# A change to a kernel

A Trainium2 kernel in Tile. Each change is traced through the code before it is run; then its result is given, and at the end why.

## The inputs

From the reference program:

~~~python
D_MODEL = 1024
BATCH = 1
SEQ = 512
DEPTH = 2
HALF = D_MODEL // 2
HGRN_HEADS = 4
HGRN_DIM = HALF // HGRN_HEADS
HGRN_CHUNK = 64
FOX_HEADS = 8
FOX_DIM = HALF // FOX_HEADS
LRU_WIDTH = HALF
LRU_BLOCKS = 8
LRU_BLOCK_DIM = LRU_WIDTH // LRU_BLOCKS
LRU_C = 8.0
CONV_WIDTH = 4
SB_HEADS = 8
SB_DIM = HALF // SB_HEADS
Q_BLOCK = 128
D_FF = -(-8 * D_MODEL // (3 * 256)) * 256
N_EVEN = (DEPTH + 1) // 2
N_ODD = DEPTH // 2
ALPHA = (2 * DEPTH) ** 0.25
BETA = (8 * DEPTH) ** -0.25
EVEN_IN = 7 * HALF + FOX_HEADS
ODD_IN = 2 * LRU_WIDTH + 3 * HALF
EPS = 1e-5
kernel_name = 'hybrid_hgrn2_fox_rglru_stickbreaking'
_drawn_inputs = setup_inputs
def setup_inputs(seed: int = 0) -> dict:
    key = jax.random.key(seed)
    ks = jax.random.split(key, 24)
    f32 = jnp.float32
    nrm = lambda k, shp, s: jax.random.normal(k, shp, f32) * s
    x = jax.random.normal(ks[0], (BATCH, SEQ, D_MODEL), f32)
    ev_w_in = nrm(ks[1], (N_EVEN, D_MODEL, EVEN_IN), D_MODEL ** -0.5)
    ev_fox_bf = 1.0 + nrm(ks[2], (N_EVEN, FOX_HEADS), 0.1)
    hgrn_lb = nrm(ks[3], (DEPTH + 1, HALF), 0.1)
    ev_hgrn_norm_g = 1.0 + nrm(ks[4], (N_EVEN, HGRN_DIM), 0.02)
    ev_w_out = nrm(ks[5], (N_EVEN, D_MODEL, D_MODEL), BETA * D_MODEL ** -0.5)
    od_w_in = nrm(ks[6], (N_ODD, D_MODEL, ODD_IN), D_MODEL ** -0.5)
    od_conv_w = nrm(ks[7], (N_ODD, CONV_WIDTH, LRU_WIDTH), CONV_WIDTH ** -0.5)
    od_conv_b = nrm(ks[8], (N_ODD, LRU_WIDTH), 0.02)
    od_gate_a_w = nrm(ks[9], (N_ODD, LRU_BLOCKS, LRU_BLOCK_DIM, LRU_BLOCK_DIM), LRU_BLOCK_DIM ** -0.5)
    od_gate_a_b = nrm(ks[10], (N_ODD, LRU_WIDTH), 0.02)
    od_gate_x_w = nrm(ks[11], (N_ODD, LRU_BLOCKS, LRU_BLOCK_DIM, LRU_BLOCK_DIM), LRU_BLOCK_DIM ** -0.5)
    od_gate_x_b = nrm(ks[12], (N_ODD, LRU_WIDTH), 0.02)
    a_c = jax.random.uniform(ks[13], (N_ODD, LRU_WIDTH), f32, 0.9, 0.999) ** (1.0 / LRU_C)
    od_lru_lambda = jnp.log(a_c) - jnp.log1p(-a_c)
    od_w_out = nrm(ks[14], (N_ODD, D_MODEL, D_MODEL), BETA * D_MODEL ** -0.5)
    ffn_w13 = nrm(ks[15], (DEPTH, D_MODEL, 2 * D_FF), D_MODEL ** -0.5)
    ffn_w2 = nrm(ks[16], (DEPTH, D_FF, D_MODEL), BETA * D_FF ** -0.5)
    ln_g = 1.0 + nrm(ks[17], (DEPTH, 2, D_MODEL), 0.02)
    ln_b = nrm(ks[18], (DEPTH, 2, D_MODEL), 0.02)
    return {'x': x, 'ev_w_in': ev_w_in, 'ev_fox_bf': ev_fox_bf, 'hgrn_lb': hgrn_lb,
            'ev_hgrn_norm_g': ev_hgrn_norm_g, 'ev_w_out': ev_w_out, 'od_w_in': od_w_in,
            'od_conv_w': od_conv_w, 'od_conv_b': od_conv_b, 'od_gate_a_w': od_gate_a_w,
            'od_gate_a_b': od_gate_a_b, 'od_gate_x_w': od_gate_x_w, 'od_gate_x_b': od_gate_x_b,
            'od_lru_lambda': od_lru_lambda, 'od_w_out': od_w_out, 'ffn_w13': ffn_w13,
            'ffn_w2': ffn_w2, 'ln_g': ln_g, 'ln_b': ln_b}
def setup_inputs(seed=0):
    import zlib
    import numpy as np
    out = dict(_drawn_inputs(seed))
    spreads = {}
    factors = {'ev_fox_bf': 64.0,
     'hgrn_lb': 6.913,
     'ev_hgrn_norm_g': 28.056,
     'od_conv_b': 3.891,
     'od_gate_a_b': 64.0,
     'od_gate_x_b': 64.0}
    for name, (base, spread) in spreads.items():
        noise = np.random.default_rng([zlib.crc32(name.encode()), seed]).standard_normal(out[name].shape)
        drawn = base * np.exp(spread * noise) if base else spread * noise
        out[name] = __import__('jax').numpy.asarray(drawn.astype(out[name].dtype))
    for name, factor in factors.items():
        out[name] = (out[name] * factor).astype(out[name].dtype)
    return out
~~~

## The kernel

This version passes the check below.

~~~python
from contextlib import ExitStack
import concourse.bass as bass
import concourse.tile as tile
from concourse import mybir
from concourse._compat import with_exitstack
F32 = mybir.dt.float32
F32R = mybir.dt.float32r
BF16 = mybir.dt.bfloat16
U8 = mybir.dt.uint8
AF = mybir.ActivationFunctionType
ALU = mybir.AluOpType
AX = mybir.AxisListType
P = 128
T = 512
D = 1024
NTB = T // P
NKB = D // P
NFB = 22
EPS = 1e-5
EXP_MAX = 41.0
ALPHA = 4.0 ** 0.25
LEVELS = (64, 32, 16, 8, 4, 2, 1)
C_LB = 0
C_NG = 12
C_BF = 13
C_LOSEL = 14
C_CW = 16
C_CB = 32
C_BA = 36
C_BX = 40
C_LAM = 44
NPP = 48
S_IA, S_FA, S_QA, S_GA, S_VB, S_QB, S_KB, S_WO0 = 0, 4, 8, 12, 16, 20, 24, 28
S_FFN0 = 36
FFN_CHUNKS = 2 * NFB + NFB
S_XR = S_FFN0 + FFN_CHUNKS
S_GR, S_QD, S_KD, S_VD, S_WO1 = S_XR + 4, S_XR + 8, S_XR + 12, S_XR + 16, S_XR + 20
S_FFN1 = S_XR + 28
NCHUNK = S_FFN1 + FFN_CHUNKS
BANKS = {"g": 2, "s": 2, "sc": 1, "ho": 1, "pt": 1, "po": 1}
EARLY = (S_IA, S_IA + 1, S_IA + 2, S_IA + 3)
W2_PARTS = (((0, 8), (8, 16), (16, 18), (18, 22)), ((0, 8), (8, 16), (16, 22)))
H2 = T // 2
class Trunk:
    def __init__(self, tc, ctx, ins, out):
        self.tc, self.nc, self.out = tc, tc.nc, out
        self.ins = ins
        self.cp = ctx.enter_context(tc.tile_pool(name="cp", bufs=1))
        tile_ = lambda n, shape, dt=F32: setattr(self, n, self.cp.tile(shape, dt, name=n))
        tile_("par", [P, NPP])
        tile_("fill", [P, 320])
        for n in ("one", "eps", "nhalf"):
            tile_(n, [P, 1])
        for n in ("lb", "oml", "sp4"):
            tile_(n, [P, 4])
        tile_("ident", [P, P])
        for n in ("identb", "foxmask", "sbmask"):
            tile_(n, [P, P], BF16)
        self.sm = ctx.enter_context(tc.tile_pool(name="sm", bufs=1))
        self.bp = ctx.enter_context(tc.tile_pool(name="bp", bufs=1))
        self.sb = ctx.enter_context(tc.tile_pool(name="sb", bufs=1))
        self.ph = None
        self.pp = ctx.enter_context(tc.tile_pool(name="pp", bufs=1, space=bass.MemoryType.PSUM))
        self.n = 0
        self.hp = 1
    def nm(self, s):
        self.n += 1
        return f"{s}_{self.n}"
    def newest(self):
        return self.nc.cur_bb.bb.instructions[-1]
    def behind(self, ins, other):
        self.tc.add_manual_dep(ins, other.name, mybir.DependencyInfo(
            mybir.DependencyClass.NoSync, mybir.DependencyReason.DATA), reason="behind")
    def phase(self, name, **slots):
        self.slots = slots
        return self.tc.tile_pool(name=name, bufs=1)
    def t2k(self, s, shape=None, dt=F32, tag="t"):
        return self.ph.tile(shape or [P, T], dt, tag=tag, bufs=self.slots[tag], name=self.nm(s))
    def small(self, s, shape):
        return self.sm.tile(shape, F32, tag="sm", bufs=16, name=self.nm(s))
    def act(self, s):
        return self.sb.tile([P, T], F32R, tag="act", bufs=16, name=self.nm(s))
    def bank(self, tag, s="ps"):
        return self.pp.tile([P, T], F32, tag=tag, bufs=BANKS[tag], name=self.nm(s))
    def setup(self):
        nc, ins = self.nc, self.ins
        cp = self.cp
        nc.scalar.preload_act_table_set("natural_log_exp_and_others")
        bp = self.bp
        self.xh = bp.tile([P, NKB, T], F32R, name="xh")
        self.xl = bp.tile([P, NKB, T], F32R, name="xl")
        self.xt = bp.tile([P, NTB, D], F32, name="xt")
        self.start()
        nc.scalar.dma_start(self.par, ins["par"])
        nc.gpsimd.memset(self.one, 1.0)
        nc.gpsimd.memset(self.eps, EPS)
        nc.gpsimd.memset(self.nhalf, -0.5)
        self.setup_lb()
    def start(self):
        nc = self.nc
        warm = self.sb.tile([P, T], BF16, tag="gb", bufs=1, name="warm")
        nc.vector.memset(warm, 0.0)
        wp = self.bank("s", "warm")
        for _ in range(9):
            nc.tensor.matmul(wp, warm[:, 0:P], warm, start=True, stop=True)
        xs = self.xt.rearrange("p b (k t) -> p (b k) t", t=T)
        ws = []
        for idx in (S_FA, S_QA):
            ws.append((self.sb.tile([P, D], F32, tag="ws", bufs=2, name=self.nm("ws")),
                       self.sb.tile([P, D], F32R, tag="wh", bufs=5, name=self.nm("wh")),
                       self.sb.tile([P, D], F32R, tag="wl", bufs=5, name=self.nm("wl")), idx))
        third = [self.sb.tile([P, T], F32, tag="act", bufs=16, name=self.nm("ws")) for _ in range(2)]
        ws.append((None, self.sb.tile([P, D], F32R, tag="wh", bufs=5, name=self.nm("wh")),
                   self.sb.tile([P, D], F32R, tag="wl", bufs=5, name=self.nm("wl")), S_GA))
        cuts = (0, 1, 2, 4, 8)
        for n, (k0, k1) in enumerate(zip(cuts, cuts[1:])):
            c = slice(k0 * P, k1 * P)
            half = slice(k0 % 4 * P, (k1 - 1) % 4 * P + P)
            sts = [ws[0][0][:, c], ws[1][0][:, c], third[k0 // 4][:, half]]
            nc.sync.dma_start(xs[:, k0, :], self.ins["xT"][:, k0, :])
            for i, st in enumerate(sts):
                (nc.scalar if i and not n else nc.sync).dma_start(st, self.ins["wst"][ws[i][3]][:, c])
            for kb in range(k0 + 1, k1):
                nc.sync.dma_start(xs[:, kb, :], self.ins["xT"][:, kb, :])
            self.put(sts[0], ws[0][1][:, c], ws[0][2][:, c])
            self.put(xs[:, k0, :], self.xh[:, k0, :], self.xl[:, k0, :])
            for i in (1, 2):
                self.put(sts[i], ws[i][1][:, c], ws[i][2][:, c])
            for kb in range(k0 + 1, k1):
                self.put(xs[:, kb, :], self.xh[:, kb, :], self.xl[:, kb, :])
        self.first = [self.bank("ggs"[i], "pj") for i in range(3)]
        for kb in range(NKB):
            k = slice(kb * P, (kb + 1) * P)
            for (st, hi, lo, idx), ps in zip(ws, self.first):
                self.mm3(ps, hi[:, k], lo[:, k], self.xh[:, kb, :], self.xl[:, kb, :], kb == 0, kb == NKB - 1)
    def setup0(self):
        nc, ins, ph = self.nc, self.ins, self.ph
        self.c16 = ph.tile([16, T], F32R, name="c16")
        self.q2 = [ph.tile([P, T], F32R, name=f"q2{e}") for e in range(2)]
        self.k2 = [ph.tile([P, T], F32R, name=f"k2{e}") for e in range(2)]
        for e in range(2):
            o = slice(64 - 64 * e, P - 64 * e)
            nc.gpsimd.memset(self.q2[e][o].bitcast(F32), 0.0)
            nc.gpsimd.memset(self.q2[e][o.start:o.start + 2].bitcast(F32), 1.0)
            nc.gpsimd.memset(self.k2[e][o].bitcast(F32), 0.0)
        self.cmean = self.odd.tile([P, P], F32, name="cmean")
        nc.gpsimd.memset(self.cmean, 1.0 / P)
        self.ones = self.odd.tile([P, P], F32, name="ones")
        nc.gpsimd.memset(self.ones, 1.0)
    def constants(self):
        nc, ins, ph, cp = self.nc, self.ins, self.ph, self.cp
        cst = self.sb.tile([P, 3, P], F32, tag="gb", bufs=1, name="cst")
        nc.sync.dma_start(cst, ins["cst"])
        cp_ = nc.gpsimd.tensor_copy
        cp_(self.ident, cst[:, 0, :])
        cp_(self.identb, cst[:, 0, :])
        cp_(self.foxmask, cst[:, 1, :])
        cp_(self.sbmask, cst[:, 2, :])
        self.lvl = self.odd.tile([P, len(LEVELS), 64], U8, name="lvl")
        lst = self.t2k("lst", [P, len(LEVELS), 64], tag="E")
        nc.sync.dma_start(lst, ins["lvl"])
        nc.gpsimd.tensor_copy(self.lvl, lst)
    def setup_lb(self):
        nc, cp = self.nc, self.cp
        lbv = self.par[:, C_LB:C_LB + 12].rearrange("p (h r) -> p h r", r=3)
        mx = self.small("mx", [P, 4])
        nc.vector.tensor_reduce(mx, lbv, axis=AX.X, op=ALU.max)
        d = self.small("d", [P, 4, 3])
        nc.vector.tensor_tensor(d, lbv, mx.unsqueeze(2).to_broadcast([P, 4, 3]), ALU.subtract)
        e = self.small("e", [P, 4, 3])
        nc.scalar.activation(e, d, AF.Exp)
        s = self.small("s", [P, 4])
        nc.vector.tensor_reduce(s, e, axis=AX.X, op=ALU.add)
        r = self.small("r", [P, 4])
        nc.vector.reciprocal(r, s)
        nc.vector.tensor_tensor(self.lb, e[:, :, 0], r, ALU.mult)
        q = self.small("q", [P, 4])
        nc.vector.tensor_tensor(q, e[:, :, 1], e[:, :, 2], ALU.add)
        nc.vector.tensor_tensor(self.oml, q, r, ALU.mult)
    def weights_early(self, idx):
        nc = self.nc
        hi, lo = [self.sb.tile([P, D], F32R, tag=n, bufs=5, name=self.nm(n)) for n in ("wh", "wl")]
        for i in range(2):
            c = slice(i * T, (i + 1) * T)
            st = self.sb.tile([P, T], F32, tag="act", bufs=16, name=self.nm("ws"))
            nc.sync.dma_start(st, self.ins["wst"][idx][:, c])
            self.put(st, hi[:, c], lo[:, c])
        return hi, lo
    def weights(self, idx, ahead=False):
        nc = self.nc
        if idx in EARLY:
            return self.weights_early(idx)
        st = self.sb.tile([P, D], F32, tag="ws", bufs=2, name=self.nm("ws"))
        nc.sync.dma_start(st, self.ins["wst"][idx])
        self.wdma = self.newest()
        if ahead:
            hi, lo = [self.t2k(n, [P, D], F32R, n) for n in ("wah", "wal")]
        else:
            hi, lo = [self.sb.tile([P, D], F32R, tag=n, bufs=5, name=self.nm(n)) for n in ("wh", "wl")]
        with self.tc.high_priority(offset=self.hp):
            nc.scalar.copy(hi, st)
            nc.vector.tensor_tensor(lo, st,     hi.bitcast(F32), ALU.subtract)
        return hi, lo
    def put(self, dst, hi, lo):
        self.nc.scalar.copy(hi, dst)
        self.nc.vector.tensor_tensor(lo, dst, hi.bitcast(F32), ALU.subtract)
    def mm3(self, ps, ah, al, bh, bl, first, last, **kw):
        mm = self.nc.tensor.matmul
        mm(ps, ah, bh, start=first, stop=False, **kw)
        mm(ps, ah, bl, start=False, stop=False, **kw)
        mm(ps, al, bh, start=False, stop=last, **kw)
    def gemm_ws(self, w, ps, c0=0, c1=T):
        hi, lo = w
        for kb in range(NKB):
            k = slice(kb * P, (kb + 1) * P)
            self.mm3(ps[:, c0:c1], hi[:, k], lo[:, k], self.xh[:, kb, c0:c1], self.xl[:, kb, c0:c1],
                     kb == 0, kb == NKB - 1)
    def proj(self, idx):
        w = self.weights(idx)
        ps = self.bank("g", "pj")
        self.gemm_ws(w, ps)
        return ps
    def proj_halves(self, ws):
        pss = [self.bank("ggss"[i], "pj") for i in range(4)]
        for c in (0, 256):
            for w, ps in zip(ws, pss):
                self.gemm_ws(w, ps, c, c + 256)
        return pss
    def proj_tok(self, idx, sink):
        ws = [self.weights(idx + j) for j in range(4)]
        for tb in range(NTB):
            t = slice(tb * P, (tb + 1) * P)
            ps = self.bank("g", "pv")
            for kb in range(NKB):
                hi, lo = ws[kb // 2]
                c = slice((kb % 2) * T, (kb % 2) * T + T)
                self.mm3(ps, self.xh[:, kb, t], self.xl[:, kb, t], hi[:, c], lo[:, c], kb == 0, kb == NKB - 1)
            sink(tb, ps)
    def values(self, idx):
        v = [self.t2k("v", tag="v") for _ in range(NTB)]
        self.proj_tok(idx, lambda tb, ps: self.nc.scalar.copy(v[tb], ps))
        return v
    def ln_params(self, i):
        nc = self.nc
        gb = self.sb.tile([P, 2, D], F32, tag="gb", bufs=1, name=self.nm("gb"))
        for j in range(2):
            nc.sync.dma_start(gb[:, j, :], self.ins["lnp"][i, j:j + 1, :].to_broadcast([P, D]))
        return gb
    def ln(self, tb, gb, last, st):
        nc = self.nc
        y = self.xt[:, tb, :]
        mv = self.small("mv", [P, 2])
        nc.vector.bn_aggr(mv, st)
        ve = self.small("ve", [P, 1])
        nc.vector.tensor_scalar(ve, mv[:, 1:2], EPS, None, ALU.add)
        rs = self.small("rs", [P, 1])
        nc.gpsimd.tensor_tensor(rs, ve, self.nhalf, ALU.pow)
        for h in range(2):
            c = slice(h * T, (h + 1) * T)
            nc.vector.scalar_tensor_tensor(y[:, c], y[:, c], mv[:, 0:1], gb[:, 0, c], ALU.subtract, ALU.mult)
            nc.vector.scalar_tensor_tensor(y[:, c], y[:, c], rs, gb[:, 1, c], ALU.mult, ALU.add)
            self.lnlast = self.newest()
            if last:
                (nc.scalar if h else nc.sync).dma_start(self.out[tb * P:(tb + 1) * P, c], y[:, c])
                continue
            ps = self.bank(("pt", "po")[h], "tr")
            for j in range(4):
                nc.tensor.transpose(ps[:, j * P:(j + 1) * P], y[:, h * T + j * P:h * T + (j + 1) * P], self.ident)
            o = (slice(None), slice(4 * h, 4 * h + 4), slice(tb * P, (tb + 1) * P))
            pv = ps.rearrange("p (j t) -> p j t", t=P)
            nc.scalar.copy(self.xh[o], pv)
            nc.vector.tensor_tensor(self.xl[o], pv, self.xh[o].bitcast(F32), ALU.subtract)
    def add_res(self, tb, h, ps, first, op=ALU.add):
        y = self.xt[:, tb, h * T:(h + 1) * T]
        if first:
            self.nc.vector.scalar_tensor_tensor(y, y, ALPHA, ps, ALU.mult, op)
        else:
            self.nc.vector.tensor_tensor(y, y, ps, op)
    def out_rows(self, acts, base, lnidx=None, nxt=None, fin=False):
        n = len(acts)
        ws = [None, None]
        def piece(tb, h):
            t = slice(tb * P, (tb + 1) * P)
            ps = self.bank("g", "po")
            for kb, (ah, al) in enumerate(acts):
                hi, lo = ws[h][kb // 2]
                c = slice((kb % 2) * T, (kb % 2) * T + T)
                self.mm3(ps, ah[:, t], al[:, t], hi[:, c], lo[:, c], kb == 0, kb == n - 1)
            self.add_res(tb, h, ps, lnidx is None)
        def load(h):
            ws[h] = [self.weights(base + h * (n // 2) + j, fin and h * (n // 2) + j >= 4) for j in range(n // 2)]
        if lnidx is None:
            for h in range(2):
                load(h)
                for tb in range(NTB):
                    piece(tb, h)
            return
        load(0)
        load(1)
        gb = self.ln_params(lnidx)
        wa = []
        if nxt:
            wa += [self.weights(nxt + i, True) for i in range(2)]
        for tb in range(NTB):
            st = self.small("st", [P, 2, 6])
            for h in range(2):
                piece(tb, h)
                self.nc.vector.bn_stats(st[:, h, :], self.xt[:, tb, h * T:(h + 1) * T])
            self.ln(tb, gb, fin, st)
            if nxt and tb == 1:
                with self.tc.issue_after(self.lnlast):
                    wa += [self.weights(nxt + i, True) for i in range(2, 4)]
        return wa
    def out_stream(self, acts, base, first):
        n = len(acts)
        for h in range(2):
            pss = [self.bank((("g", "g", "s", "s"), ("sc", "ho", "pt", "po"))[h][i], "po") for i in range(NTB)]
            for j in range(n // 2):
                hi, lo = self.weights(base + h * (n // 2) + j)
                for i in range(2):
                    kb = 2 * j + i
                    ah, al = acts[kb]
                    c = slice(i * T, (i + 1) * T)
                    for tb in range(NTB):
                        t = slice(tb * P, (tb + 1) * P)
                        self.mm3(pss[tb], ah[:, t], al[:, t], hi[:, c], lo[:, c], kb == 0, kb == n - 1)
            for tb in range(NTB):
                self.add_res(tb, h, pss[tb], first)
    def fm(self, tag):
        if tag == "act":
            return self.sb.tile([P, 2, H2], F32R, tag="act", bufs=16, name=self.nm("fm"))
        return self.t2k("fm", [P, 2, H2], F32R, "fm")
    def put2(self, src):
        hi, lo = self.fm("act"), self.fm("fm")
        self.put(src, hi, lo)
        return hi, lo
    def forms(self, s):
        nc = self.nc
        q = s.rearrange("p a (h t) -> p (a h) t", t=H2)
        uv = self.put2(q[:, 0:4:2, :])
        d = self.t2k("d", [P, 2, H2], tag="d")
        nc.vector.tensor_tensor(d, q[:, 0:4:3, :], q[:, 1:2, :].to_broadcast([P, 2, H2]), ALU.subtract)
        dd = self.put2(d)
        v1 = self.fm("act")
        self.put(q[:, 3, :], v1[:, 0, :], v1[:, 1, :])
        nc.vector.scalar_tensor_tensor(q[:, 1, :], d[:, 0, :], -1.0, q[:, 3, :], ALU.mult, ALU.subtract)
        nc.vector.scalar_tensor_tensor(q[:, 0, :], q[:, 1, :], -1.0, q[:, 2, :], ALU.mult, ALU.subtract)
        ee = self.put2(q[:, 0:2, :])
        at = lambda p, i: (p[0][:, i, :], p[1][:, i, :])
        return {"u0": at(uv, 0), "v0": at(uv, 1), "u0-u1": at(dd, 0), "v1-u1": at(dd, 1),
                "s4": at(ee, 0), "s2": at(ee, 1), "v1": (v1[:, 0, :], v1[:, 1, :])}
    def products7(self, fs, base, first):
        nc = self.nc
        n = len(fs)
        seen = set()
        def load(dst, j, k, c, add=False):
            src = self.ins["wst"][base + (k - 1) * n + 2 * c + j - 1]
            if add:
                nc.gpsimd.dma_start(dst, src, accum_op=ALU.add)
            else:
                nc.sync.dma_start(dst, src)
        def split(st):
            hi, lo = [self.sb.tile([P, D], F32R, tag=t, bufs=5, name=self.nm(t)) for t in ("wh", "wl")]
            with self.tc.high_priority(offset=self.hp):
                self.put(st, hi, lo)
            return hi, lo
        def held(tag, j):
            ts = [self.t2k("w" + tag, [P, D], tag=tag) for _ in range(n // 2)]
            for c, t in enumerate(ts):
                load(t, j, j, c)
            return ts
        def plain(j, k):
            ws = []
            for c in range(n // 2):
                st = self.sb.tile([P, D], F32, tag="ws", bufs=2, name=self.nm("ws"))
                load(st, j, k, c)
                ws.append(split(st))
            return ws
        def summed(ts, nxt=None):
            ws = []
            for c, t in enumerate(ts):
                ws.append(split(t))
                if nxt:
                    load(t, *nxt, c, True)
            return ws
        def product(ws, name, ps, start=False, stop=False):
            for m, f in enumerate(fs):
                (hi, lo), (ah, al) = ws[m // 2], f[name]
                c = slice(m % 2 * T, m % 2 * T + T)
                for b in range(2):
                    t = slice(b * P, (b + 1) * P)
                    self.mm3(ps[b], ah[:, t], al[:, t], hi[:, c], lo[:, c], start and m == 0, stop and m == n - 1,
                             skip_group_check=True)
        def result(i, k, ps, op):
            for b in range(2):
                self.add_res(2 * (i - 1) + b, k - 1, ps[b], first and (i, k) not in seen, op)
            seen.add((i, k))
        a = [self.bank(t, "fa") for t in ("sc", "ho")]
        c = [self.bank(t, "fc") for t in ("pt", "po")]
        x, y = held("wah", 1), held("wal", 2)
        product(summed(x, (1, 2)), "u0", a, True)
        result(1, 1, a, ALU.add)
        product(summed(x, (2, 2)), "v1-u1", c, True)
        result(2, 2, c, ALU.subtract)
        product(summed(x, (2, 1)), "s2", a)
        result(1, 2, a, ALU.subtract)
        product(summed(y, (1, 2)), "s4", c, stop=True)
        result(1, 2, c, ALU.subtract)
        product(summed(y), "u0-u1", a)
        result(2, 2, a, ALU.subtract)
        d = [self.bank("s", "fd") for _ in range(2)]
        product(plain(2, 1), "v0", d, True, True)
        result(1, 1, d, ALU.add)
        product(summed(x), "v1", a, stop=True)
        result(2, 1, a, ALU.add)
    def ffn(self, base, wa, lnidx, nxt=None):
        nc = self.nc
        idx = base
        parts = W2_PARTS[nxt is None]
        for pi, (k0, k1) in enumerate(parts):
            seven = k1 - k0 == 8
            acts, fs = [], []
            blocks = list(range(k0, k1))
            if pi == 0:
                groups = [[0, 1]] + [[k] for k in range(2, k1)]
            else:
                groups = [[k] for k in blocks]
            for g in groups:
                ws, pss = [], []
                for k in g:
                    for _ in range(2):
                        ws.append(wa.pop(0) if wa else self.weights(idx))
                        pss.append(self.bank("gs"[k % 2], "pf"))
                        idx += 1
                if len(g) > 1:
                    for c in range(2):
                        for w, ps in zip(ws, pss):
                            self.gemm_ws(w, ps, c * 256, c * 256 + 256)
                else:
                    for w, ps in zip(ws, pss):
                        self.gemm_ws(w, ps)
                for i, k in enumerate(g):
                    pa, pb = pss[2 * i], pss[2 * i + 1]
                    if k % 2 == 0:
                        s = self.t2k("s", [P, 2, T], tag="s")
                    h = s[:, k % 2, :]
                    nc.scalar.activation(h, pa, AF.Silu)
                    nc.vector.tensor_tensor(h, h, pb, ALU.mult)
                    if not seven:
                        hh, hl = self.act("hh"), self.act("hl")
                        self.put(h, hh, hl)
                        acts.append((hh, hl))
                    elif k % 2:
                        fs.append(self.forms(s))
            if pi == len(parts) - 1:
                wa = self.out_rows(acts, idx, lnidx, nxt, nxt is None)
            elif seven:
                self.products7(fs, idx, pi == 0)
            else:
                self.out_stream(acts, idx, pi == 0)
            idx += k1 - k0
        return wa
    def hgrn_head(self, h, z=None, qp=None, gp=None):
        nc = self.nc
        A = nc.scalar.activation
        if z is None:
            z = self.proj(S_FA + h)
        e = self.t2k("e", tag="E")
        nc.vector.tensor_scalar(e, z, -EXP_MAX, None, ALU.max)
        A(e, e, AF.Exp, scale=-1.0)
        L = self.t2k("L", tag="E")
        A(L, e, AF.Ln, bias=self.one)
        bb = self.t2k("bb", [P, 2, T], tag="bb")
        b = bb[:, 1, :]
        A(b, e, AF.Ln, bias=self.one, scale=self.lb[:, h:h + 1])
        nc.vector.tensor_tensor(b, b, L, ALU.subtract)
        for c in range(4):
            cc = slice(c * P, (c + 1) * P)
            nc.vector.tensor_tensor_scan(b[:, cc], self.ones, b[:, cc], 0.0, ALU.mult, ALU.add)
        nc.scalar.mul(bb[:, 0, :], b, -1.0)
        A(L, L, AF.Exp, scale=-1.0)
        kq = self.t2k("kq", [P, 2, T], tag="kq")
        k, q = kq[:, 0, :], kq[:, 1, :]
        nc.vector.scalar_tensor_tensor(k, e, self.oml[:, h:h + 1], L, ALU.mult, ALU.mult)
        if qp is None:
            qp = self.proj(S_QA + h)
        nc.scalar.copy(q, qp)
        if gp is None:
            gp = self.proj(S_GA + h)
        G = self.t2k("G", tag="G")
        nc.vector.tensor_scalar(G, gp, -EXP_MAX, None, ALU.max)
        A(G, G, AF.Exp, scale=-1.0)
        A(G, G, AF.Ln, bias=self.one)
        A(G, G, AF.Exp, scale=-1.0)
        nc.vector.scalar_tensor_tensor(G, gp, self.par[:, C_NG:C_NG + 1], G, ALU.mult, ALU.mult)
        if h == 0:
            self.va = self.values(S_IA)
            self.constants()
        v = self.va
        hs = slice(h * P, (h + 1) * P)
        acc = self.t2k("acc", tag="acc")
        ps = self.bank("sc", "dg")
        for c in range(4):
            cc = slice(c * P, (c + 1) * P)
            nc.tensor.matmul(ps[:, cc], k[:, cc], q[:, cc], start=True, stop=True)
        nc.vector.tensor_tensor(acc.rearrange("p (c t) -> p c t", t=P), ps.rearrange("p (c t) -> p c t", t=P),
                                self.ident.unsqueeze(1).to_broadcast([P, 4, P]), ALU.mult)
        kd = self.t2k("kd", tag="E")
        b3 = b[:, 0:384].rearrange("p (c t) -> p c t", t=P)
        kd3 = kd[:, 0:384].rearrange("p (c t) -> p c t", t=P)
        nc.vector.tensor_tensor(kd3, b3[:, :, P - 1:P].to_broadcast([P, 3, P]), b3, ALU.subtract)
        A(kd[:, 0:384], kd[:, 0:384], AF.Exp)
        nc.vector.tensor_tensor(kd[:, 0:384], kd[:, 0:384], k[:, 0:384], ALU.mult)
        pt = self.bank("ho", "kt")
        for c in range(3):
            cc = slice(c * P, (c + 1) * P)
            nc.tensor.transpose(pt[:, cc], kd[:, cc], self.ident)
        kdt = self.t2k("kdt", tag="ks")
        nc.scalar.copy(kdt[:, 0:384], pt[:, 0:384])
        pst = self.bank("ho", "st")
        for c in range(3):
            cc = slice(c * P, (c + 1) * P)
            nc.tensor.matmul(pst[:, cc], kdt[:, cc], v[c][:, hs], start=True, stop=True)
        for l0 in range(0, len(LEVELS), 2):
            group = list(enumerate(LEVELS))[l0:l0 + 2]
            Es = []
            for li, w in group:
                n = T // (2 * w)
                vw = lambda a: a.rearrange("p (n two w) -> p n two w", two=2, w=w)
                E = self.t2k("E", tag="E")
                halves = lambda a: bass.AP(tensor=a.tensor, offset=a.offset,
                                           ap=[a.ap[0], [2 * w, n], [T + w, 2], [1, w]])
                mid = bass.AP(tensor=bb.tensor, offset=bb.offset + T + w - 1,
                              ap=[bb.ap[0], [2 * w, n], [-T, 2], [0, w]])
                nc.vector.tensor_tensor(vw(E), halves(bb), mid, ALU.add)
                A(E, E, AF.Exp)
                nc.vector.tensor_tensor(vw(E), vw(E), halves(kq), ALU.mult)
                Es.append(E)
            made = self.newest()
            ps = self.bank("sc", "sc")
            for g, (li, w) in enumerate(group):
                E = Es[g]
                for c in range(4):
                    cc = slice(c * P, (c + 1) * P)
                    rhs = E[:, cc].rearrange("p (n two w) -> p n two w", two=2, w=w)[:, :, 1, :]
                    for u in (0, 64)[:1 if w == 64 else 2]:
                        nc.tensor.matmul(ps[u:u + 64, g * 256 + c * 64:g * 256 + (c + 1) * 64],
                                         E[:, c * P + u:c * P + u + 64], rhs, start=True, stop=True)
                        if not (g or c or u):
                            self.behind(self.newest(), made)
            for g, (li, w) in enumerate(group):
                m = slice(0, 64 if w == 64 else P)
                lv = self.lvl[m, li, :].unsqueeze(1).to_broadcast([m.stop, 4, 64])
                nc.vector.copy_predicated(
                    acc[m].rearrange("p (c n two w) -> p c n two w", c=4, two=2, w=w)[:, :, :, 1, :],
                    lv.rearrange("p c (n w) -> p c n w", w=w),
                    ps[m, g * 256:g * 256 + 256].rearrange("p (c n w) -> p c n w", c=4, w=w))
        eb = self.t2k("eb", tag="es")
        A(eb, b, AF.Exp)
        st = self.t2k("stt", tag="ks")
        nc.vector.tensor_copy(st[:, 0:P], pst[:, 0:P])
        for c in (1, 2):
            cc = slice(c * P, (c + 1) * P)
            nc.vector.scalar_tensor_tensor(st[:, cc], st[:, (c - 1) * P:c * P], eb[:, (c + 1) * P - 1:(c + 1) * P],
                                           pst[:, cc], ALU.mult, ALU.add)
        nc.vector.tensor_tensor(eb[:, P:T], eb[:, P:T], q[:, P:T], ALU.mult)
        po = self.bank("ho", "o")
        for c in range(4):
            cc = slice(c * P, (c + 1) * P)
            nc.tensor.matmul(po[:, cc], v[c][:, hs], acc[:, cc], start=True, stop=c == 0)
            if c:
                nc.tensor.matmul(po[:, cc], st[:, (c - 1) * P:c * P], eb[:, cc], start=False, stop=True)
        sq = self.t2k("sq", tag="es")
        A(sq, po, AF.Square)
        pm = self.bank("sc", "ms")
        nc.tensor.matmul(pm, self.cmean, sq, start=True, stop=True)
        A(sq, pm, AF.Ln, bias=self.eps)
        A(sq, sq, AF.Exp, scale=-0.5)
        nc.vector.tensor_tensor(sq, sq, po, ALU.mult)
        nc.vector.tensor_tensor(sq, sq, G, ALU.mult)
        yh, yl = self.act("yh"), self.act("yl")
        self.put(sq, yh, yl)
        return yh, yl
    def fox_gates(self):
        nc = self.nc
        st = self.t2k("wfs", [P, NKB * 32], tag="p")
        nc.sync.dma_start(st, self.ins["wfb"])
        xs = self.xt.rearrange("p b (k t) -> p (b k) t", t=T)
        pf = self.bank("g", "pf4")
        for i in range(2):
            for g in range(4):
                kb = 4 * i + g
                nc.tensor.matmul(pf[32 * g:32 * g + 32, :], st[:, 32 * kb:32 * kb + 32], xs[:, kb, :], start=i == 0,
                                 stop=i == 1)
        f4 = self.t2k("f4", tag="pT")
        nc.scalar.copy(f4, pf)
        fold = self.odd.tile([P, 16], F32, name="fold")
        nc.vector.tensor_reduce(fold, self.ident.rearrange("p (g m) -> p m g", m=32)[:, 0:16, :], axis=AX.X, op=ALU.add)
        ps = self.bank("g", "pfb")
        nc.tensor.matmul(ps[0:16, :], fold, f4, start=True, stop=True)
        bf = self.par[0:16, C_BF:C_BF + 1]
        a = self.t2k("fa", tag="p")
        m = self.t2k("fm", tag="p")
        nc.scalar.activation(a[0:16], ps[0:16, :], AF.Abs, bias=bf)
        nc.scalar.activation(a[0:16], a[0:16], AF.Exp, scale=-1.0)
        nc.scalar.activation(a[0:16], a[0:16], AF.Ln, bias=self.one[0:16])
        nc.vector.tensor_scalar(m[0:16], ps[0:16, :], bf, 0.0, ALU.add, ALU.min)
        nc.vector.tensor_tensor(a[0:16], a[0:16], m[0:16], ALU.subtract)
        nc.gpsimd.memset(m[0:16], 1.0)
        nc.vector.tensor_tensor_scan(a[0:16], m[0:16], a[0:16], 0.0, ALU.mult, ALU.add)
        h16 = self.t2k("c16h", [16, T], F32R, tag="pT")
        nc.scalar.copy(h16, a[0:16])
        nc.vector.scalar_tensor_tensor(self.c16, h16.bitcast(F32), self.par[0:16, C_LOSEL:C_LOSEL + 1], a[0:16],
                                       ALU.mult, ALU.add)
    def qk_pair(self, iq, ik, low, high=None):
        nc = self.nc
        hv = (slice(0, 64), slice(64, P))
        if self.qk4:
            x = self.sb.tile([P, 4, T], F32R, tag="gb", bufs=1, name=self.nm("qk"))
            qs, ks = (x[:, 0, :], x[:, 1, :]), (x[:, 2, :], x[:, 3, :])
        else:
            qs, ks = [[self.t2k("qk", dt=F32R, tag="qk") for _ in range(2)] for _ in range(2)]
        qp = self.proj(iq)
        for e, d in enumerate(hv):
            nc.scalar.mul(qs[e][d], qp[d], 0.125)
            if high:
                nc.scalar.mul(high[e][d], qp[d], 0.125)
            nc.vector.scalar_tensor_tensor(qs[e][hv[1 - e]], qp[d], 0.125, qs[e][d].bitcast(F32), ALU.mult,
                                           ALU.subtract)
        kp = self.proj(ik)
        for e, d in enumerate(hv):
            nc.scalar.copy(ks[e][d], kp[d])
            (nc.vector.tensor_copy if self.qk4 else nc.scalar.copy)(ks[e][hv[1 - e]], kp[d])
            nc.vector.tensor_tensor(low[e][d], kp[d], ks[e][d].bitcast(F32), ALU.subtract)
        return qs, ks
    def fox_pair(self, hp, v):
        nc = self.nc
        A = nc.scalar.activation
        k2 = self.k2
        for e in range(2):
            o, h = 64 - 64 * e, 2 * hp + e
            nc.gpsimd.dma_start(k2[e][o:o + 2].bitcast(F32), self.c16[2 * h:2 * h + 2].bitcast(F32))
        q, k = self.qk_pair(S_QB + hp, S_KB + hp, k2, self.q2)
        yh, yl = self.act("yh"), self.act("yl")
        po = self.bank("po", "po")
        pT = self.t2k("pT", [P, 20 * P], tag="pT")
        at = ((15, -6), (1, 5))
        for i in range(NTB):
            n = (i + 1) * P
            c = slice(i * P, n)
            both = 2 * n <= T
            ss = []
            for e in range(2):
                if e and both:
                    s = ss[0][0], n
                else:
                    s = self.bank("s", "s"), 0
                ss.append(s)
                ps = s[0][:, s[1]:s[1] + n]
                nc.tensor.matmul(ps, q[e][:, c], k[e][:, 0:n], start=True, stop=False)
                nc.tensor.matmul(ps, self.q2[e][:, c], k2[e][:, 0:n], start=False, stop=False)
                nc.tensor.matmul(ps[:, c], self.identb, self.foxmask, start=False, stop=True)
            nm, rs, ri = [self.small(x, [P, 2]) for x in ("nm", "rs", "ri")]
            if both:
                nc.vector.tensor_reduce(nm, ss[0][0][:, 0:2 * n].rearrange("p (e n) -> p e n", e=2), axis=AX.X,
                                        op=ALU.max, negate=True)
            for e in range(2):
                ps = ss[e][0][:, ss[e][1]:ss[e][1] + n]
                if not both:
                    nc.vector.tensor_reduce(nm[:, e:e + 1], ps, axis=AX.X, op=ALU.max, negate=True)
                p = self.t2k("p", tag="p")
                A(p[:, 0:n], ps, AF.Exp, bias=nm[:, e:e + 1], accum_out=rs[:, e:e + 1])
                nc.vector.reciprocal(ri[:, e:e + 1], rs[:, e:e + 1])
                A(p[:, 0:n], p[:, 0:n], AF.Copy, scale=ri[:, e:e + 1])
                if not (both and e):
                    pt = self.bank("pt", "pt")
                t0 = n if both and e else 0
                o, step = at[e]
                for j in range(i + 1):
                    m = j if step > 0 else i - j
                    nc.tensor.transpose(pt[:, t0 + m * P:t0 + (m + 1) * P], p[:, j * P:(j + 1) * P], self.ident)
                lo = o + i + (0 if step > 0 else i * step)
                dst = bass.AP(tensor=pT.tensor, offset=pT.offset + lo * P,
                              ap=[pT.ap[0], [abs(step) * P, i + 1], [1, P]])
                nc.vector.tensor_copy(dst, pt[:, t0:t0 + n].rearrange("p (j t) -> p j t", t=P))
        cp = self.newest()
        for j in range(NTB):
            for e in range(2):
                h = 2 * hp + e
                x = (at[e][0] + at[e][1] * j + j) * P
                nc.tensor.matmul(po[64 * e:64 * e + 64, j * P:T], v[j][:, h * 64:h * 64 + 64], pT[:, x:x + T - j * P],
                                 start=j == 0, stop=j == NTB - 1)
                if j == 0 and e == 0:
                    self.behind(self.newest(), cp)
        self.put(po, yh, yl)
        return yh, yl
    def layer0(self):
        nc = self.nc
        self.setup0()
        self.qk4 = True
        ya, yb = [], []
        for h in range(4):
            ya.append(self.hgrn_head(h, *(self.first if h == 0 else ())))
            if h == 0:
                self.fox_gates()
                vb = self.values(S_VB)
                with self.tc.issue_after(self.wdma):
                    nc.sync.dma_start(self.xt, self.ins["x"].rearrange("(b p) d -> p b d", p=P))
            yb.append(self.fox_pair(h, vb))
            if h == 3:
                self.out_rows([ya[0], yb[0], ya[1], yb[1]], S_WO0)
        return [ya[2], yb[2], ya[3], yb[3]]
    def griffin(self, xr):
        nc, cp = self.nc, self.cp
        A = nc.scalar.activation
        par = self.par
        lam = par[:, C_LAM:C_LAM + 4]
        ab = self.small("ab", [P, 4])
        A(ab, lam, AF.Abs)
        A(ab, ab, AF.Exp, scale=-1.0)
        d = self.small("d", [P, 4])
        nc.vector.tensor_scalar(d, ab, 2.0, None, ALU.add)
        nc.vector.reciprocal(d, d)
        s = self.small("s", [P, 4])
        nc.vector.tensor_tensor(s, ab, d, ALU.mult)
        s2 = self.small("s2", [P, 4])
        nc.vector.tensor_tensor(s2, s, s, ALU.mult)
        acc = self.small("acc", [P, 4])
        nc.vector.tensor_scalar(acc, s2, 1.0 / 17, 1.0 / 15, ALU.mult, ALU.add)
        for m in (13, 11, 9, 7, 5, 3, 1):
            nc.vector.tensor_tensor(acc, acc, s2, ALU.mult)
            nc.vector.tensor_scalar(acc, acc, 1.0 / m, None, ALU.add)
        nc.vector.tensor_tensor(acc, acc, s, ALU.mult)
        mn = self.small("mn", [P, 4])
        nc.vector.tensor_scalar(mn, lam, -1.0, 0.0, ALU.mult, ALU.max)
        sp4 = self.sp4
        nc.vector.scalar_tensor_tensor(sp4, acc, 2.0, mn, ALU.mult, ALU.add)
        nc.vector.tensor_scalar(sp4, sp4, 4.0, None, ALU.mult)
        gw = [self.t2k("gw", [P, 4, P], tag="qk") for _ in range(2)]
        for i in range(2):
            nc.scalar.dma_start(gw[i], self.ins["gw"][i])
        st = []
        igs, gts = [self.t2k("ig", [P, 20 * P], tag="pT") for _ in range(2)]
        for j in range(4):
            ps = xr[j]
            xp = self.sb.tile([P, T], F32, tag="act", bufs=16, name=self.nm("xp"))
            nc.scalar.copy(xp, ps)
            xc = self.t2k("xc", tag="l")
            w = lambda t: par[:, C_CW + 4 * j + t:C_CW + 4 * j + t + 1]
            nc.vector.tensor_scalar(xc, xp, w(3), par[:, C_CB + j:C_CB + j + 1], ALU.mult, ALU.add)
            for t in (1, 2, 3):
                nc.vector.scalar_tensor_tensor(xc[:, t:T], xp[:, 0:T - t], w(3 - t), xc[:, t:T], ALU.mult, ALU.add)
            pa = self.bank("sc", "pa")
            nc.tensor.matmul(pa, gw[0][:, j, :], xc, start=True, stop=True)
            px = self.bank("ho", "px")
            nc.tensor.matmul(px, gw[1][:, j, :], xc, start=True, stop=True)
            r = self.t2k("r", tag="z")
            A(r, pa, AF.Sigmoid, bias=par[:, C_BA + j:C_BA + j + 1])
            ig = igs[:, j * T:(j + 1) * T]
            A(ig, px, AF.Sigmoid, bias=par[:, C_BX + j:C_BX + j + 1])
            A(r, r, AF.Tanh, scale=sp4[:, j:j + 1])
            tanh = self.newest()
            nc.vector.tensor_tensor(ig, ig, xc, ALU.mult)
            st.append((r, ig))
        with self.tc.issue_after(tanh):
            nc.scalar.preload_act_table_set("natural_log_exp_and_others")
            pre = self.newest()
        for j in range(4):
            t, ix = st[j]
            dn = self.t2k("dn", tag="l")
            nc.vector.tensor_scalar(dn, t, 0.5, 0.5, ALU.mult, ALU.add)
            w = self.t2k("w", tag="l")
            with self.tc.issue_after(pre):
                A(w, dn, AF.Ln)
            A(w, w, AF.Exp, scale=-1.0)
            nc.vector.tensor_tensor(dn, dn, w, ALU.mult)
            nc.vector.tensor_scalar(dn, dn, -1.0, 2.0, ALU.mult, ALU.add)
            nc.vector.tensor_tensor(w, w, dn, ALU.mult)
            nc.vector.tensor_scalar(t, t, 1e-19, None, ALU.max)
            with self.tc.issue_after(pre):
                A(t, t, AF.Ln)
            A(t, t, AF.Exp, scale=0.5)
            fin = self.newest()
            nc.vector.tensor_tensor(ix, ix, t, ALU.mult)
            nc.vector.tensor_tensor(ix, ix, w, ALU.mult)
            nc.vector.tensor_scalar(w, w, 1.0, None, ALU.subtract)
            nc.vector.tensor_tensor_scan(ix, w, ix, 0.0, ALU.mult, ALU.add)
        for j in range(4):
            nc.scalar.copy(gts[:, j * T:(j + 1) * T], self.proj(S_GR + j))
        with self.tc.issue_after(fin):
            A(gts[:, 0:4 * T], gts[:, 0:4 * T], AF.Gelu_apprx_tanh)
            gi = self.newest()
        with self.tc.issue_after(gi):
            nc.scalar.preload_act_table_set("natural_log_exp_and_others")
        ys = []
        for j in range(4):
            ix = st[j][1]
            nc.vector.tensor_tensor(ix, ix, gts[:, j * T:(j + 1) * T], ALU.mult)
            yh, yl = self.act("yh"), self.act("yl")
            self.put(ix, yh, yl)
            ys.append((yh, yl))
        return ys
    def sb_pair(self, hp, v):
        nc = self.nc
        A = nc.scalar.activation
        q, k = self.qk_pair(S_QD + hp, S_KD + hp, self.kz)
        yh, yl = self.act("yh"), self.act("yl")
        po = self.bank("ho", "po")
        tiles = (((0, 3, 0),), ((1, 3, 0),), ((0, 2, 0), (0, 0, 384)), ((1, 2, 0), (1, 0, 384)), ((0, 1, 0), (1, 1, 256)))
        pT = self.t2k("pT", [P, 20 * P], tag="pT")
        at = ((15, -6), (1, 5))
        rev = lambda a: a[:, ::-1]
        for ti, parts in enumerate(tiles):
            tag = "zl"[ti % 2]
            l = self.t2k("l", tag=tag)
            ps = self.bank(("s", "s", "sc")[ti % 3], "z")
            for e, i, o in parts:
                n = (i + 1) * P
                c = slice(i * P, n)
                nc.tensor.matmul(ps[:, o:o + n], q[e][:, c], k[e][:, 0:n], start=True, stop=False)
                nc.tensor.matmul(ps[:, o:o + n], q[e][:, c], self.kz[e][:, 0:n], start=False, stop=False)
                nc.tensor.matmul(ps[:, o + i * P:o + n], self.identb, self.sbmask, start=False, stop=True)
            A(l, ps, AF.Abs)
            A(l, l, AF.Exp, scale=-1.0)
            A(l, l, AF.Ln, bias=self.one)
            nc.vector.scalar_tensor_tensor(l, ps, 0.0, l, ALU.max, ALU.add)
            for e, i, o in parts:
                r = rev(l[:, o:o + (i + 1) * P])
                nc.vector.tensor_tensor_scan(r, self.ones1[:, 0:(i + 1) * P], r, 0.0, ALU.mult, ALU.add)
            nc.vector.tensor_tensor(l, ps, l, ALU.subtract)
            pt = self.bank(("pt", "po")[ti % 2], "pt")
            for e, i, o in parts:
                b, step = at[e]
                for j in range(i + 1):
                    m = j if step > 0 else i - j
                    nc.tensor.transpose(pt[:, o + m * P:o + (m + 1) * P], l[:, o + j * P:o + (j + 1) * P], self.ident)
            for e, i, o in parts:
                b, step = at[e]
                lo = b + i + (0 if step > 0 else i * step)
                dst = bass.AP(tensor=pT.tensor, offset=pT.offset + lo * P,
                              ap=[pT.ap[0], [abs(step) * P, i + 1], [1, P]])
                A(dst, pt[:, o:o + (i + 1) * P].rearrange("p (j t) -> p j t", t=P), AF.Exp)
        cp = self.newest()
        for j in range(NTB):
            for e in range(2):
                h = 2 * hp + e
                x = (at[e][0] + at[e][1] * j + j) * P
                nc.tensor.matmul(po[64 * e:64 * e + 64, j * P:T], v[j][:, h * 64:h * 64 + 64], pT[:, x:x + T - j * P],
                                 start=j == 0, stop=j == NTB - 1)
                if j == 0 and e == 0:
                    self.behind(self.newest(), cp)
        self.put(po, yh, yl)
        return yh, yl
    def layer1(self, xr):
        self.qk4 = False
        self.kz = [self.t2k("kz", dt=F32R, tag="kz") for _ in range(2)]
        for e in range(2):
            self.nc.gpsimd.memset(self.kz[e][64 - 64 * e:P - 64 * e].bitcast(F32), 0.0)
        self.ones1 = self.t2k("ones", tag="one")
        self.nc.gpsimd.memset(self.ones1, 1.0)
        yc = self.griffin(xr)
        self.hp = 600
        v = self.values(S_VD)
        self.hp = 600
        yd = []
        for hp in range(4):
            yd.append(self.sb_pair(hp, v))
            if hp == 3:
                self.out_rows(yc, S_WO1)
        self.hp = 1
        return yd
@with_exitstack
def hybrid_trunk_kernel(ctx: ExitStack, tc: tile.TileContext, out, **ins):
    t = Trunk(tc, ctx, ins, out)
    t.setup()
    with t.phase("l0", v=8, p=2, pT=1, E=5, bb=1, kq=1, G=1, acc=1, ks=1, es=1) as t.ph, \
            tc.tile_pool(name="odd", bufs=1) as t.odd:
        y = t.layer0()
    with t.phase("f0", s=2, d=1, fm=12, wah=4, wal=4) as t.ph:
        wa = t.out_rows(y, S_WO0 + 4, 0, S_FFN0)
        wa = t.ffn(S_FFN0, wa, 1, S_XR)
        xr = t.proj_halves(wa)
    with t.phase("l1", v=4, qk=7, kz=2, z=5, l=4, pT=2, one=1) as t.ph:
        y = t.layer1(xr)
    with t.phase("f1", s=2, d=1, fm=12, wah=4, wal=4) as t.ph:
        wa = t.out_rows(y, S_WO1 + 4, 2, S_FFN1)
        t.ffn(S_FFN1, wa, 3)
def _ws(w):
    n = w.shape[1] // P
    return w.reshape(NKB, P, n, P).transpose(2, 1, 0, 3).reshape(n, P, D)
def _xs(w):
    return w.reshape(4, 2, P, T).transpose(0, 2, 1, 3).reshape(4, P, D)
def _rows(w, order):
    import numpy as np
    n = len(order) // 2
    r = np.stack([w[k * P:(k + 1) * P] for k in order])
    return r.reshape(n, 2, P, 2, T).transpose(3, 0, 2, 1, 4).reshape(2 * n, P, D)
def _ffn(w13, w2, w2_parts):
    import numpy as np
    a = _ws(w13[:, :NFB * P])
    b = _ws(w13[:, NFB * P:])
    ab = np.stack([a, b], 1).reshape(2 * NFB, P, D)
    parts = []
    for i, (k0, k1) in enumerate(w2_parts):
        parts.append(ab[2 * k0:2 * k1])
        parts.append(_rows(w2, [k0 + i for i in (0, 2, 1, 3, 4, 6, 5, 7)] if k1 - k0 == 8 else range(k0, k1)))
    return np.concatenate(parts)
def layout(inp):
    import numpy as np
    a = {k: np.ascontiguousarray(v) for k, v in inp.items()}
    f = np.float32
    x = a["x"].reshape(T, D)
    o = {"x": x, "xT": np.ascontiguousarray(x.reshape(T, NKB, P).transpose(2, 1, 0))}
    e = a["ev_w_in"][0]
    d = a["od_w_in"][0]
    H = T
    col = lambda w, i: w[:, i * H:(i + 1) * H]
    o["wst"] = np.concatenate([
        _xs(col(e, 2)), _ws(col(e, 1)), _ws(col(e, 0)), _ws(col(e, 3)), _xs(col(e, 6)), _ws(col(e, 4)), _ws(col(e, 5)),
        _rows(a["ev_w_out"][0], [0, 4, 1, 5]), _rows(a["ev_w_out"][0], [2, 6, 3, 7]), _ffn(a["ffn_w13"][0], a["ffn_w2"][0], W2_PARTS[0]),
        _ws(col(d, 0)), _ws(col(d, 1)), _ws(col(d, 2)), _ws(col(d, 3)), _xs(col(d, 4)),
        _rows(a["od_w_out"][0], range(4)), _rows(a["od_w_out"][0], range(4, 8)), _ffn(a["ffn_w13"][1], a["ffn_w2"][1], W2_PARTS[1])])
    assert o["wst"].shape == (NCHUNK, P, D)
    fb = e[:, 7 * H:].reshape(NKB, P, 8).transpose(1, 0, 2)
    o["wfb"] = np.ascontiguousarray(np.concatenate([np.repeat(fb, 2, 2), np.zeros((P, NKB, 16), f)], 2).reshape(P, NKB * 32))
    pr = np.zeros((P, NPP), f)
    ch = lambda v: v.reshape(4, P).T
    pr[:, C_LB:C_LB + 12] = a["hgrn_lb"].reshape(3, 4, P).transpose(2, 1, 0).reshape(P, 12)
    pr[:, C_NG] = a["ev_hgrn_norm_g"][0]
    pr[0:16, C_BF] = np.repeat(a["ev_fox_bf"][0], 2)
    pr[1:16:2, C_LOSEL] = -1.0
    pr[:, C_CW:C_CW + 16] = a["od_conv_w"][0].reshape(4, 4, P).transpose(2, 1, 0).reshape(P, 16)
    pr[:, C_CB:C_CB + 4] = ch(a["od_conv_b"][0])
    pr[:, C_BA:C_BA + 4] = ch(a["od_gate_a_b"][0])
    pr[:, C_BX:C_BX + 4] = ch(a["od_gate_x_b"][0])
    pr[:, C_LAM:C_LAM + 4] = ch(a["od_lru_lambda"][0])
    o["par"] = pr
    gw = np.zeros((2, P, 4, P), f)
    for i, n in enumerate(("od_gate_a_w", "od_gate_x_w")):
        w = a[n][0]
        for b in range(8):
            s = 64 * (b % 2)
            gw[i, s:s + 64, b // 2, s:s + 64] = w[b]
    o["gw"] = gw
    o["lnp"] = np.ascontiguousarray(
        np.stack([a["ln_g"].reshape(4, D), a["ln_b"].reshape(4, D)], 1))
    r = np.arange(P)
    cst = np.zeros((P, 3, P), f)
    cst[:, 0, :] = np.eye(P)
    cst[:, 1, :] = np.where(r[None, :] > r[:, None], -1e30, 0)
    cst[:, 2, :] = np.where(r[None, :] >= r[:, None], -1e30, 0)
    o["cst"] = cst
    lv = np.zeros((P, len(LEVELS), 64), f)
    for i, w in enumerate(LEVELS):
        t = np.arange(P).reshape(-1, 2, w)[:, 1, :].reshape(-1)
        m = (r[:, None] // (2 * w) == t[None, :] // (2 * w)) & (r[:, None] % (2 * w) < w)
        lv[:, i] = m
    o["lvl"] = lv
    return o
def kernel(**inputs):
    import concourse.bacc as bacc
    from concourse.bass_utils import run_bass_kernel_spmd
    import numpy as np
    ins = layout(inputs)
    nc = bacc.Bacc("TRN2", target_bir_lowering=False, num_devices=1)
    arrays = {f"in_{n}": v for n, v in ins.items()}
    aps = {n: nc.dram_tensor(f"in_{n}", v.shape, mybir.dt.from_np(v.dtype), kind="ExternalInput").ap()
           for n, v in ins.items()}
    out = nc.dram_tensor("out_y", (T, D), F32, kind="ExternalOutput").ap()
    with tile.TileContext(nc) as tc:
        hybrid_trunk_kernel(tc, out, **aps)
    r = run_bass_kernel_spmd(nc, [arrays], core_ids=[0])
    return r.results[0]["out_y"].reshape(1, T, D)
~~~

## The check

Each version is built for the chip and then run in the instruction-level simulator with its race detector on. The run must end, and the outputs must be finite and agree with the reference within bounds. A version can fail by a data race, a semaphore race, a deadlock, NaN or inf, wrong values, a read of memory that it has not written, or a refusal by the build. The simulator fills memory that was never written with NaN and refuses most reads of bytes that still belong to an earlier tile. Tile gives a tile its slot at its first write; tiles of one tag take their slots in the order in which the code first writes them, while other ready work may be reordered; a deadlock over slots is found when the kernel is built.

## Change 1, to the kernel above

~~~diff
--- before.py
+++ after.py
@@ -143,8 +143,8 @@
             nc.gpsimd.memset(self.q2[e][o].bitcast(F32), 0.0)
             nc.gpsimd.memset(self.q2[e][o.start:o.start + 2].bitcast(F32), 1.0)
             nc.gpsimd.memset(self.k2[e][o].bitcast(F32), 0.0)
-        self.cmean = self.odd.tile([P, P], F32, name="cmean")
-        nc.gpsimd.memset(self.cmean, 1.0 / P)
+        self.cmean = self.odd.tile([P, P], F32R, name="cmean")
+        nc.gpsimd.memset(self.cmean.bitcast(F32), 1.0 / P)
         self.ones = self.odd.tile([P, P], F32, name="ones")
         nc.gpsimd.memset(self.ones, 1.0)
     def constants(self):
@@ -573,7 +573,10 @@
         sq = self.t2k("sq", tag="es")
         A(sq, po, AF.Square)
         pm = self.bank("sc", "ms")
-        nc.tensor.matmul(pm, self.cmean, sq, start=True, stop=True)
+        sh, sl = self.t2k("sh", dt=F32R, tag="ks"), self.t2k("sl", dt=F32R, tag="es")
+        self.put(sq, sh, sl)
+        nc.tensor.matmul(pm, self.cmean, sh, start=True, stop=False)
+        nc.tensor.matmul(pm, self.cmean, sl, start=False, stop=True)
         A(sq, pm, AF.Ln, bias=self.eps)
         A(sq, sq, AF.Exp, scale=-0.5)
         nc.vector.tensor_tensor(sq, sq, po, ALU.mult)
~~~

### Trace

1. The diff by hunk.
 - Hunk 1, `setup0`: `cmean` [128,128] in pool `odd` becomes F32R. Its memset on gpsimd goes through `.bitcast(F32)`.
 - Hunk 2, `hgrn_head`: two new [128,512] F32R tiles, `sh` in tag `ks` and `sl` in tag `es`. `self.put(sq, sh, sl)` fills them. One fp32 matmul into `pm` (tag `sc`) becomes two F32R matmuls with start/stop flags True/False, then False/True.

2. `cmean`: is it written before it is read, in a legal form? `nc.gpsimd.memset(self.cmean.bitcast(F32), 1.0 / P)` writes all 128x128 words in SBUF, and `setup0` runs before the first `hgrn_head`. F32 and F32R are both 4 bytes, so the size stays at 512 bytes per partition. The value is 1/128, a power of two, so reduced precision loses nothing. Its only reader is the `pm` matmul. This place closes.

3. The operands of `put`: `self.nc.scalar.copy(hi, dst)` reads `sq` and writes `sh`. Then `tensor_tensor(lo, dst, hi.bitcast(F32), ALU.subtract)` reads `sq` and `sh` and writes `sl`. All are SBUF tiles of 128x512, legal on ScalarE and VectorE. Each new matmul has F32R on both sides and a [128,512] fp32 output, one 2 KiB bank.

4. Accumulation into `pm`: does the second matmul add onto the first? The first has `start=True` over the whole bank and the second has `start=False` over the same 512 columns. The Trainium skill's PSUM page says that the first clears the written-bits of its zero region and sets those of its output, after which a matmul without that flag accumulates. Nothing else opens a group in this `sc` bank between them. The sum is cmean·(sh+sl), so the values would agree closely with the old mean.

5. Tag `ks` has one slot, from `t.phase("l0", ... ks=1, es=1)`. Its first writes within one head run: `kdt`, `stt`, then `sh`.
 - `kdt` is last read by the three `pst` matmuls.
 - `st` ("stt") is last read by `nc.tensor.matmul(po[:, cc], st[:, (c - 1) * P:c * P], ...)` at c=3.
 - `sh` is first written after `A(sq, po, AF.Square)`, which itself needs all of `po`.
 Can `st` be released before `sh` needs the slot? Yes: none of its readers depends on `sh`. For heads 1 to 3, `kdt` follows the previous head's `sh`, whose last reader is the first `pm` matmul. The chain through `ks` has no cycle of its own.

6. Tag `es` also has one slot. Its first writes in head 0 run: `eb`, `sq`, then the new `sl`.
 - `eb` is last read by the c=3 matmul into `po`, so `sq` can take the slot when `A(sq, po, AF.Square)` runs.
 - `sl` is first written by the subtraction in `put`, so it needs the slot released by `sq`.
 Is `sq` finished there? The subtraction that writes `sl` reads `sq` itself. After the matmuls come `A(sq, pm, AF.Ln, bias=self.eps)`, `A(sq, sq, AF.Exp, scale=-0.5)`, the multiplies by `po` and `G`, and `self.put(sq, yh, yl)`. All of them use the same `sq` tile.

7. The wait chain for head 0:
 - the write of `sl` waits for the single `es` slot, held by `sq`;
 - the release of `sq` waits for all its accessors, including the Ln write and `self.put(sq, yh, yl)`;
 - the Ln reads `pm`, which needs `matmul(pm, self.cmean, sl, start=False, stop=True)`;
 - that matmul reads `sl`, which is not yet written.
 The chain closes on itself. Could reordering break it? Each link is a data dependency or the slot itself, so no schedule helps. Could another slot serve `sl`? `t2k` passes `bufs=self.slots[tag]`, which is 1 for `es`, and the pool gives one tag no other storage.

8. Remaining place: does any size change complicate the slots? `sh` and `sl` are 2 KiB per partition, equal to the existing `ks` and `es` tiles, so neither tag grows and space does not fail first. No later code reads either new tile.

9. Weighing. The dtype, flag, bank and size questions close. The `es` cycle occurs in the first head on every schedule and is found when Tile allocates slots, before any simulation. The forecast is a deadlock over slots, with `sl` waiting on `sq`.

Verdict before the run: it deadlocks (chance of passing: 2 in 100).

### Result

The version deadlocked.

~~~text
DeadlockException: Deadlock detected!
Tile sl_74_594 (needed by I-596, InstTensorTensor from kernel.py::206) is waiting for a slot of tag 'es' of pool 'l0' (bufs=1); all of that tag's slots are held by sq_71_590.
Tile E_178_1161 (needed by I-1162, InstTensorTensor from kernel.py::535) is waiting for a slot of tag 'E' of pool 'l0' (bufs=5); all of that tag's slots are held by E_172_1111, E_173_1115, E_175_1134, E_176_1138, kd_168_1097.
Tile dg_167_1091 (needed by I-1092, InstMatmult from kernel.py::505) is waiting for a slot of tag 'sc' of pool 'pp' (bufs=1); all of that tag's slots are held by ms_72_592.
Tile kt_169_1101 (needed by I-1102, InstMatmult from kernel.py::517) is waiting for a slot of tag 'ho' of pool 'pp' (bufs=1); all of that tag's slots are held by o_70_582.
Tile G_165_1084 (needed by I-1085, InstTensorScalarPtr from kernel.py::491) is waiting for a slot of tag 'G' of pool 'l0' (bufs=1); all of that tag's slots are held by G_25_299.
Tile pj_248_1492 (needed by I-1493, InstMatmult from kernel.py::209) is waiting for a slot of tag 'g' of pool 'pp' (bufs=2); all of that tag's slots are held by pj_164_1059, pj_240_1445.
Tile wh_334_1953 (needed by I-1955, InstTensorCopy from kernel.py::201) is waiting for a slot of tag 'wh' of pool 'sb' (bufs=5); all of that tag's slots are held by wh_246_1488, wh_250_1520, wh_282_1704, wh_286_1741, wh_326_1906.
Tile po_203_1313 (needed by I-1429, InstMatmult from kernel.py::694) is waiting for a slot of tag 'po' of pool 'pp' (bufs=1); all of that tag's slots are held by po_115_848.
Tile ws_369_2167 (needed by I-2168, InstDMACopy from kernel.py::194) is waiting for a slot of tag 'ws' of pool 'sb' (bufs=2); all of that tag's slots are held by ws_333_1951, ws_337_1983.
If the tiles on a line above must be live at the same time, raise bufs= for their tag or give some of them another tag.
  line 973, in kernel: with tile.TileContext(nc) as tc:
~~~

## Trying a fix

Step 7 already holds the fault: `sl_74_594`, needed by I-596, waits for the one slot of tag `es`, held by `sq_71_590`. A repair must give `sl` storage free before `sq` retires; tag `acc` is free once the `po` matmuls end, at no extra space.

~~~diff
--- before.py
+++ after.py
@@ -574,5 +574,5 @@
         A(sq, po, AF.Square)
         pm = self.bank("sc", "ms")
-        sh, sl = self.t2k("sh", dt=F32R, tag="ks"), self.t2k("sl", dt=F32R, tag="es")
+        sh, sl = self.t2k("sh", dt=F32R, tag="ks"), self.t2k("sl", dt=F32R, tag="acc")
         self.put(sq, sh, sl)
         nc.tensor.matmul(pm, self.cmean, sh, start=True, stop=False)
~~~

The last readers of `acc` are the `po` matmuls, which `sq` already follows, so `sl` can take that slot without waiting for `sq`. The next head's `acc` waits only for the second `pm` matmul. Both tiles are 2 KiB per partition, so no pool grows. The remaining risk is a fault hidden behind the build, in the F32R operands or the accuracy of the split mean; exact 1/128 and the existing bitcast memsets make that small. Chance of passing: 93 in 100.

The patched version passed the check.

The run confirms that with `sl` in `acc` the build finds no deadlock and the values stay within bounds; the patched version was not run on a chip. The patch cures the fault for the check and keeps the whole split. It adds no new wait in `acc`: the next head's first write of `acc` already needs the `sc` bank that `pm` holds until the Ln. Raising `es` to 2 would also serve, for 2 KiB more per partition; whether that fits is untested.

## Why change 1 failed

The rule is that a tile's slot goes free only after the last access of the tile. That a tile takes its slot at its first write comes from the check's description; that the release waits for the last access is how Tile's release works.

Before the change these lines were safe because the fp32 matmul read `sq` directly, so no further `es` tile was needed until the next head's `eb`.

On a chip. The build stops while the instructions are being ordered, so no program exists and nothing reaches a chip.

The trace in hindsight. Steps 6 and 7 decided it: step 6 shows `sq` still in use after the matmuls, and step 7 follows the ring through `pm`. The head 0 placement agrees with `G_25_299`, `ms_72_592` and `o_70_582` still being held.

Step 2 is false in "Its only reader is the `pm` matmul": after the change two matmuls read `cmean`, one with `sh` and one with `sl`. This does not touch the finding.

The failure left the values, flags and operand types of steps 2 to 4 open. The patched version keeps those lines and passes the check, which supports them in the simulator. The `ks` reasoning of step 5 also stands in that version, where `sh` keeps its tag.

To carry over. When a change adds a tile to a tag with one slot, list the accesses of the tile already in that slot: if any comes after the new tile's write and depends on it, directly or through other tiles or slots, or the write itself reads the old tile, the slots deadlock.
